# A change to a kernel

A Trainium2 kernel in raw Bass. Each change is traced through the code before it is run; then its result is given, and at the end why.

## The inputs

From the reference program:

~~~python
D_MODEL = 1024
BATCH = 1
SEQ = 512
DEPTH = 2
POOL_WIDTH = D_MODEL // 4
FOURIER_WIDTH = D_MODEL // 4
ATTN_WIDTH = D_MODEL // 2
POOL_WINDOWS = (2, 4, 8, 16)
N_POOL_GROUPS = len(POOL_WINDOWS)
POOL_GROUP_DIM = POOL_WIDTH // N_POOL_GROUPS
N_FOURIER_GROUPS = 4
FOURIER_GROUP_DIM = FOURIER_WIDTH // N_FOURIER_GROUPS
ATTN_HEADS = 4
ATTN_HEAD_DIM = ATTN_WIDTH // (2 * ATTN_HEADS)
ATTN_V_DIM = 2 * ATTN_HEAD_DIM
Q_BLOCK = 128
D_FF = 2816
IN_COLS = POOL_WIDTH + FOURIER_WIDTH + 3 * ATTN_WIDTH
NORM_EPS = 1e-6
HEAD_DIM = 64
N_HEADS_MOBA = 6
N_HEADS_DIL = 6
N_HEADS_MEM = 4
D_MOBA = N_HEADS_MOBA * HEAD_DIM
D_DIL = N_HEADS_DIL * HEAD_DIM
D_MEM = N_HEADS_MEM * HEAD_DIM
D_MIX = D_MOBA + D_DIL + D_MEM
D_IN = 4 * D_MOBA + 4 * D_DIL + 2 * D_MEM
N_MEM = 256
MOBA_BLOCK = 256
MOBA_TOPK = 3
MOBA_Q_CHUNK = 32
DIL_PATTERNS = ((128, 1), (512, 4), (2048, 16))
ROPE_THETA = 10000.0
EPS = 1e-6
_drawn_inputs = setup_inputs
def setup_inputs(seed=0):
    out = dict(first_inputs(seed))
    for name, value in second_inputs(seed + 1).items():
        if name != "x":
            out[name + "_2"] = value
    return out
def setup_inputs(seed=0):
    import zlib
    import numpy as np
    out = dict(_drawn_inputs(seed))
    spreads = {}
    factors = {'mem_2': 2.718, 'norm_g_2': 8.0, 'mem_norm_g_2': 8.0, 'qk_g_2': 8.0}
    for name, (base, spread) in spreads.items():
        noise = np.random.default_rng([zlib.crc32(name.encode()), seed]).standard_normal(out[name].shape)
        drawn = base * np.exp(spread * noise) if base else spread * noise
        out[name] = __import__('jax').numpy.asarray(drawn.astype(out[name].dtype))
    for name, factor in factors.items():
        out[name] = (out[name] * factor).astype(out[name].dtype)
    return out
~~~

## The kernel

This version passes the check below. Parts that the changes do not touch are left out, as marked.

~~~python
from contextlib import ExitStack
import math
import numpy as np
import concourse.bass as bass
from concourse import mybir
F32 = mybir.dt.float32
F32R = mybir.dt.float32r
ALU = mybir.AluOpType
ACT = mybir.ActivationFunctionType
AX_X = mybir.AxisListType.X
P = 128
D = 1024
T = 512
KB = D // P
TB = T // P
LAYERS = 2
# ... lines 17 to 26 left out
OUT_PANELS = 4
LAYER1_PANELS = 2 * FFN_PANELS + MIX_PANELS + OUT_PANELS
GROUPS = 8
LAYER2_PANELS = 2 * GROUPS + OUT_PANELS
BASE2 = LAYERS * LAYER1_PANELS
# ... lines 32 to 43 left out
G_NORM, G_MEM, G_QK, NV2 = 0, 8, 16, 32
# ... lines 45 to 58 left out
NORMED = ("a", "f", "q", "k", "v")
# ... lines 60 to 63 left out
STEPS = 8
MEM_UNITS = 2 * TB
GROUP_PAIRS = GROUPS - 2
UNITS2 = MEM_UNITS + GROUP_PAIRS * TB
class Stage:
    def __init__(self, l, gi, branch):
        self.l, self.gi, self.branch = l, gi, branch
        self.memory = branch is None
        self.last = gi == GROUPS - 1
        if self.memory:
            self.every, self.widths = 1, [256] * MEM_UNITS
            self.u0, self.outs0 = UNITS2 * l, GROUPS * l
        else:
            self.every, self.widths = 2, [P * (b + 1) for b in range(TB)]
            self.u0 = UNITS2 * l + MEM_UNITS + TB * (gi - 2)
            self.outs0 = GROUPS * l + gi
# ... lines 80 to 84 left out
def lagged(here, before, s, lag):
    i = s - lag
    stage = here if i >= 0 else before
    i %= STEPS
    if stage is None or s - lag >= STEPS or i % stage.every:
        return None
    return stage, i // stage.every
def ends_group(u):
    return u % TB == TB - 1
def run_stages(l, step, producer, last=None, tail=None):
# ... lines 95 to 101 stand in the diff
    for s in range(LAG_Y):
        step(None, before, s, tail)
def shape_constants():
    i = np.arange(P)
    consts = np.zeros((P, NC), np.float64)
    consts[:, C_ID * P:(C_ID + 1) * P] = np.eye(P)
# ... lines 108 to 111 left out
    lag = i[:, None] + (T - P) - np.arange(TOE)[None]
    dist = np.abs(lag)
    causal = np.where(lag >= 0, 0.0, MASKED)
    count = ((lag <= 128).astype(int) + (lag % 4 == 0) + (lag % 16 == 0)) * (lag >= 0)
    dilated = np.where(count > 0, np.log(np.maximum(count, 1)), MASKED)
    t = np.arange(T)
    recip = np.zeros((P, 2, T))
    for g, w in enumerate(WINDOWS):
        cnt = np.minimum(t + w - 1 - w // 2 + 1, T) - np.maximum(t - w // 2, 0)
        recip[64 * (g % 2):64 * (g % 2) + 64, g // 2] = 1.0 / cnt
    inv = (10000.0 ** (-np.arange(32, dtype=np.float32) / np.float32(32))).astype(np.float32)
    ang = (t.astype(np.float32)[:, None] * inv[None]).astype(np.float32).astype(np.float64)
    sign = np.where(i % 64 < 32, -1.0, 1.0)[:, None]
    rope = np.stack([np.cos(ang).T[i % 32], sign * np.sin(ang).T[i % 32]], 1)
    c64 = 2 * np.pi * np.outer(np.arange(64), np.arange(64)) / 64
    chan = np.zeros((P, 2, P))
    for g in range(2):
        s = slice(64 * g, 64 * g + 64)
        chan[s, 0, s] = np.cos(c64) / 8
        chan[s, 1, s] = np.sin(c64) / 8
    cs = 2 * np.pi * (np.outer(t, t) % T) / T
    seq = np.stack([np.cos(cs), -np.sin(cs)]) / math.sqrt(T)
# ... lines 134 to 141 left out
def build(nc, x, mem, stream, vecs1, vecs2, final_g, lamv, consts, dist, masks, recip, rope, out):
    ctx = ExitStack()
    with ctx:
# ... lines 145 to 149 left out
        h_hi = sb("h_hi", [P, KB, T], F32R)
        h_lo = sb("h_lo", [P, KB, T], F32R)
# ... lines 152 to 156 left out
        v2_all = sb("v2_all", [P, LAYERS * NV2])
# ... lines 158 to 162 left out
        scale2 = sb("scale2", [P, T])
        eps2 = sb("eps2", [P, T])
        sq = sb("sq", [P, 2, T])
# ... lines 166 to 168 left out
        hraw = sb("hraw", [P, 2, T])
# ... lines 170 to 215 left out
        rope_sb = sb("rope_sb", [P, 2, T], F32, two)
# ... lines 217 to 222 left out
        xs = sb("xs", [P, 2, T], F32, two)
# ... lines 224 to 237 left out
        ps = ctx.enter_context(nc.psum_tensor("ps", [P, 8, 512], F32))
# ... lines 239 to 244 left out
        lo_split = sem("lo_split")
        panel_done = sem("panel_done")
# ... lines 247 to 259 left out
        gate_raw = sem("gate_raw")
# ... lines 261 to 290 left out
        chunk_ready = sem("chunk_ready")
        hn_in = sem("hn_in")
        hn_mm = sem("hn_mm")
        hn_ms = sem("hn_ms")
        hn_rot = sem("hn_rot")
        xs_ready = sem("xs_ready")
        turned = sem("turned")
        hn_guess = sem("hn_guess")
        hn_out = sem("hn_out")
        v_in = sem("v_in")
# ... lines 301 to 303 left out
        g_in = sem("g_in")
# ... lines 305 to 313 left out
        def _(sp):
# ... lines 315 to 322 left out
            def turn(l, gi, j):
                rot = 12 * l + 2 * (gi - 2) + j
                sp.wait_ge(xs_ready, rot + 1)
                if rot:
                    sp.wait_ge(hn_rot, rot)
                for i in range(4):
                    o, n = 32 * i, 32 * (i ^ 1)
                    sp.dma_start(hraw[o:o + 32, 1, :], xs[n:n + 32, j, :]).then_inc(turned, 16)
# ... lines 331 to 352 left out
        def _(pe):
            def three(dst, l_hi, l_lo, r_hi, r_lo, first, last):
                pe.matmul(dst, l_hi, r_hi, start=first, stop=False)
                pe.matmul(dst, l_hi, r_lo, start=False, stop=False)
                return pe.matmul(dst, l_lo, r_hi, start=False, stop=last)
            def panel(p):
                pe.wait_ge(lo_split, p + 1)
            def first_panel(n, p, s):
# ... lines 361 to 368 left out
                mm.then_inc(panel_done, 1)
                pe.wait_ge(square_sum, n + 1)
                pe.matmul(ps[:, SUM_BANK, :], const(C_MEAN), sq[:, 0, :], start=True, stop=True).then_inc(mean_ready, 1)
            def up(p, c, s):
# ... lines 373 to 378 left out
                mm.then_inc(panel_done, 1)
            def down(p, d, s, F, first=False, last=False):
# ... lines 381 to 391 left out
                mm.then_inc(panel_done, 1)
# ... lines 393 to 411 left out
            def project_out(p0, odd, ready, order=range(KB), begun=(0, 0, 0, 0)):
                for j in range(OUT_PANELS):
# ... lines 414 to 421 left out
                    mm.then_inc(panel_done, 1)
# ... lines 423 to 426 left out
            def mixer1(l, n, p0):
                lo0 = NU * l
                def finish(i, mm):
                    mm.then_inc(unit_ready if MIX_UNITS[i][3] is None else panel_done, 1)
# ... lines 431 to 464 left out
                for e in range(2):
# ... lines 466 to 474 left out
                    if e == 0:
                        mm.then_inc(panel_done, 1)
                i += 2
                for j in range(2):
# ... lines 479 to 490 left out
                    if j == 0:
                        mm.then_inc(panel_done, 1)
# ... lines 493 to 551 left out
            def chunk_slices(s):
                return [t[:, s, :].rearrange("p (k g n) -> p k g n", k=KB, g=2) for t in (w_hi, w_lo)]
            def mem_chunk(c, p, act_hi, act_lo, width):
# ... lines 555 to 560 left out
                mm.then_inc(panel_done if c % 2 else chunk_ready, 1)
            def head_mean(G, j, width):
                pe.wait_ge(hn_in, 2 * G + j + 1)
# ... lines 564 to 591 left out
            def attention_step(here, before, s, produce):
                unit = lagged(here, before, s, 0)
                if unit:
                    stage, u = unit
                    if s == 0 and not here.memory:
                        pe.wait_ge(hn_out, GROUPS * here.l + here.gi + 1)
                    if u and stage.memory:
                        pe.wait_ge(t_exp, stage.u0 + u)
                    elif not stage.memory:
                        pe.wait_ge(t_exp if u == 0 and before.memory else t_max, stage.u0 + u)
                    scores(stage, u).then_inc(t_scores, 1)
                unit = lagged(here, before, s, LAG_OUT)
                if unit and ends_group(unit[1]):
                    stage, u = unit
                    pe.wait_ge(t_tlo, stage.u0 + u + 1)
                    if not stage.memory:
                        pe.wait_ge(v_tlo, 7 * stage.l + stage.gi)
                    elif u >= TB:
                        pe.wait_ge(t_y, stage.outs0 + 1)
                    outputs(stage, u).then_inc(t_o, 1)
                unit = lagged(here, before, s, LAG_TR)
                if unit:
                    stage, u = unit
                    pe.wait_ge(t_att, stage.u0 + u + 1)
                    if not stage.memory:
                        pe.wait_ge(t_tlo, stage.u0 + u)
                    elif u >= 2:
                        pe.wait_ge(t_tlo, stage.u0 + u - 1)
                    for h in range(2):
                        for kb in range(stage.widths[u] // P):
                            if stage.memory:
                                n = 256 * h + P * kb
                                dst, src = ps[:, 2 + u % 2, n:n + P], att2[:, h, 256 * (u % 2) + P * kb:256 * (u % 2) + P * kb + P]
                            else:
# ... lines 626 to 667 stand in the diff
            def stack2(l):
                n = 3 * LAYERS + l
                p0 = BASE2 + LAYER2_PANELS * l
                g0 = GROUPS * l
                pe.wait_ge(memh_ready, 8 * (l + 1))
                for c in range(4):
# ... lines 674 to 678 left out
                mem_chunk(0, p0 + 2, h_hi, h_lo, T)
# ... lines 680 to 684 left out
                mem_chunk(1, p0 + 2, h_hi, h_lo, T)
                pe.wait_ge(hn_ms, 2 * g0 + 2)
                head_mean(g0 + 1, 0, T)
                pe.wait_ge(v_in, 7 * l + 1)
                mem_chunk(2, p0 + 2, h_hi, h_lo, T)
                head_mean(g0 + 1, 1, T)
                pe.wait_ge(scale_in, l + 1)
                for c in range(2):
                    for tb in range(2):
                        mm = pe.transpose(ps[:, 4, 256 * tb + P * c:256 * tb + P * c + P],
# ... lines 695 to 700 stand in the diff
                    if s > 3:
                        return
                    g = s // 2
                    if s == 0:
                        panel(p0 + 2 * GROUPS)
                        pe.wait_ge(t_max, UNITS2 * (l + 1))
# ... lines 707 to 709 left out
                def beside_last(s):
                    if s == 2:
                        panel(p0 + 2 * GROUPS + 1)
# ... lines 713 to 716 left out
                run_stages(l, attention_step, producer, beside_last, tail)
                project_out(p0 + 2 * GROUPS, 0, lambda i: pe.wait_ge(y_ready, 8 * l + i + 1), Y_ORDER,
                            (KB - 1, STEPS - 2, 0, 0))
            pe.wait_ge(in_small, 16 * 5)
            pe.wait_ge(lam_in, 1)
            pe.matmul(ps[:, 7, 0:4], newt[0:64, 0, 0:P], hraw[0:64, 0, 0:4],
# ... lines 723 to 732 left out
        def _(act):
            def split(p, s):
                act.wait_ge(raw_ready[s], 8 * (p - s) + 16)
                for half in range(2):
                    c = slice(PANEL // 2 * half, PANEL // 2 * (half + 1))
                    act.activation(w_hi[:, s, c], raw[:, s, c], ACT.Copy).then_inc(hi_split, 1)
            def split_after(p, s):
                act.wait_ge(panel_done, p + 1)
                split(p + 2, s)
            def guesses(src, width, done):
# ... lines 743 to 746 left out
                act.activation(newt[:, 0, w], guess[:, 0, w], ACT.Square).then_inc(done, 1)
            def pair_guesses(width):
# ... lines 749 to 751 left out
                act.activation(newt[:, :, w], guess[:, :, w], ACT.Square).then_inc(hn_guess, 1)
            def gain1(l, at):
                return v1_all[:, NV1 * l + at:NV1 * l + at + KB]
            def gained(n, gain, last_panel=None, odd=0, h_used=False):
                def square(i):
                    slot = (sq[:, 0, :], sq[:, 1, :], hraw[:, 0, :], hraw[:, 1, :],
                            ps[:, 4, :], ps[:, 6, :], ps[:, 7, :], ps[:, 5, :])[i]
                    act.activation(slot, x_sb[:, DONE_ORDER[i], :], ACT.Square).then_inc(square_ready, 1)
                def high(i):
                    m = DONE_ORDER[i]
                    act.activation(h_hi[:, m, :], x_sb[:, m, :], ACT.Copy,
                                   scale=gain[:, m:m + 1]).then_inc(h_hi_ready, 1)
                if h_used:
# ... lines 765 to 767 left out
                    act.wait_ge(panel_done, last_panel + 1)
# ... lines 769 to 779 left out
            def gained2(n, gain, last_panel, h_used):
                def square(i):
                    act.activation(y[:, i, :], x_sb[:, DONE_ORDER[i], :], ACT.Square).then_inc(square_ready, 1)
                def high(i):
                    m = DONE_ORDER[i]
                    act.activation(h_hi[:, m, :], x_sb[:, m, :], ACT.Copy,
                                   scale=gain[:, m:m + 1]).then_inc(h_hi_ready, 1)
# ... lines 787 to 797 left out
            def feed_forward(F, p0, odd, before_two=False):
                def two_silu(i):
                    for e in range(2):
                        split_after(p0 + 2 * i + e, (odd + e) % 2)
                        act.wait_ge(gate_in, FB * F + 2 * i + e + 1)
                        act.activation(hraw[:, e, :], hraw[:, e, :], ACT.Silu).then_inc(silu_ready, 1)
                if F == 0:
                    two_silu(0)
                    act.wait_ge(in_two, 16)
                    act.activation(mem_sqs[:], mem_sb[:], ACT.Square).then_inc(mem_sq, 1)
# ... lines 808 to 813 left out
                    act.activation(newt[:, 1, 0:256], guess[:, 1, 0:256], ACT.Square).then_inc(mem_guess, 1)
# ... lines 815 to 817 left out
                for d in range(DOWN_PANELS - 1):
                    split_after(pd + d, (odd + d) % 2)
                    if before_two and d == 7:
                        load_memory()
                        act.dma_start(mask[:].rearrange("p a n -> p (a n)"), masks).then_inc(in_two, 16)
                        act.dma_start(rope_sb[:].rearrange("p a n -> p (a n)"), rope).then_inc(in_two, 16)
            def mixer1(l, p0):
                act.dma_start(dist_sb[:], dist).then_inc(in_mix, 16)
                act.dma_start(rec_sb[:].rearrange("p a n -> p (a n)"), recip).then_inc(in_mix, 16)
                for i, (kind, c, bank, ends) in enumerate(MIX_UNITS):
# ... lines 828 to 837 left out
                    else:
                        act.wait_ge(panel_done, p0 + ends + 1)
                    src, scale = hraw[:, i % 2, :] if kind in NORMED else ps[:, bank, :], 1.0
# ... lines 841 to 854 left out
                    else:
                        dst, scale = h_hi[:, c, :], gain1(l, G_POOL)[:, c:c + 1]
                    act.activation(dst, src, ACT.Copy, scale=scale).then_inc(unit_hi, 1)
                    if (kind, c) == ("pool", 1):
                        split_after(p0 + ends, (ends + 1) % 2)
                def head_bias(h):
                    if h >= 2:
                        act.wait_ge(s_max, UNITS1 * l + TB * (h - 1))
                    act.activation(bias[:, h % 2, :], dist_sb[:], ACT.Copy, scale=-SLOPES[h]).then_inc(bias_ready, 1)
# ... lines 864 to 867 left out
                for s in range(UNITS1 + 7):
                    if s >= 6 and (s - 6) % TB == TB - 1 and s - 6 < UNITS1:
                        h = (s - 6) // TB
                        act.wait_ge(s_o, 2 * (HEADS1 * l + h + 1))
                        act.activation(sq[:, 0, :], ps[:, 6 + h % 2, :], ACT.Square).then_inc(s_osq, 1)
# ... lines 873 to 884 left out
                    if 3 <= s <= UNITS1 + 2:
# ... lines 886 to 890 left out
                        act.activation(at_hi[:, :, P * b:P * b + P],
                                       ps[:, 4 + u % 2, :].rearrange("p (k n) -> p k n", k=TB),
                                       ACT.Copy).then_inc(s_thi, 1)
                for j in range(OUT_PANELS - 1):
                    split_after(p0 + MIX_PANELS + j, (j + 1) % 2)
            def head_norm_in(j, bank, width, gain):
                w = slice(0, width)
                g = v2_all[:, bass.ds(gain, 1)]
                act.activation(xs[:, j, w], ps[:, bank, w], ACT.Copy, scale=g)
                act.activation(sq[:, j, w], ps[:, bank, w], ACT.Square).then_inc(hn_in, 1)
            def mean_square(i, j, bank, width):
# ... lines 902 to 918 stand in the diff
                unit = lagged(here, before, s, LAG_TR)
                if unit:
                    stage, u = unit
                    b, kbs = u % TB, stage.widths[u] // P
                    act.wait_ge(t_tr, stage.u0 + u + 1)
                    if b == 0 and (u or not stage.memory):
                        act.wait_ge(t_o, stage.outs0 + u // TB)
                    if stage.memory:
# ... lines 927 to 929 left out
                    act.activation(pt_hi[:, :, 0:kbs, P * b:P * b + P], src, ACT.Copy).then_inc(t_thi, 1)
                unit = lagged(here, before, s, 0)
                if unit:
                    stage, u = unit
                    act.wait_ge(t_max, stage.u0 + u + 1)
                    for h in range(2):
                        if stage.memory:
                            w, src = slice(256 * (u % 2), 256 * (u % 2) + 256), ps[:, h, 0:256]
                        else:
                            w = slice(0, stage.widths[u])
                            src = prob2[:, h, w]
# ... lines 941 to 978 stand in the diff
                if l == 0:
                    gained2(3 * LAYERS, fin_g2, p0 - 1, False)
                else:
                    gained2(3 * LAYERS + l, v2_all[:, NV2 * l + G_NORM:NV2 * l + G_NORM + KB], p0 - 1, True)
                qk = NV2 * l + G_QK
                act.wait_ge(panel_done, p0 + 1)
                split(p0 + 2, 0)
                head_norm_in(0, 0, 256, qk)
                head_norm_in(1, 1, 256, qk + 1)
                act.wait_ge(chunk_ready, 2 * g0 + 2)
                act.activation(hraw[:, 0, 0:256], ps[:, 2, 0:256], ACT.Copy)
                act.wait_ge(panel_done, p0 + 2)
                act.activation(hraw[:, 1, 0:256], ps[:, 3, 0:256], ACT.Copy).then_inc(v_in, 1)
                split(p0 + 3, 1)
# ... lines 993 to 996 left out
                act.wait_ge(chunk_ready, 2 * g0 + 3)
                act.wait_ge(hn_out, g0 + 1)
# ... lines 999 to 1003 left out
                act.activation(y[:, 2:4 - l, :], att2[:, n, :], ACT.Square).then_inc(scale_guess, 1)
                act.wait_ge(panel_done, p0 + 3)
                head_norm_in(1, 1, T, qk + 3)
                split(p0 + 4, 0)
                act.wait_ge(hn_ms, 2 * g0 + 4)
                pair_guesses(T)
                act.wait_ge(v_tr, 7 * l + 1)
                for h in range(2):
                    ins = act.activation(
                        vm_hi[:, :, :, h, 64 * h:64 * h + 64],
                        ps[:, 4, :].rearrange("p (t c n) -> p t c n", t=2, c=2)[:, :, :, 64 * h:64 * h + 64], ACT.Copy)
# ... lines 1015 to 1020 stand in the diff
            def load_memory():
                act.dma_start(memn[:].rearrange("p k n -> p (k n)"), mem).then_inc(in_two, 16)
            act.dma_start(x_sb[:].rearrange("p k n -> p (k n)"), x).then_inc(in_x, 16)
            for dst, src in ((cst, consts), (v1_all, vecs1), (v2_all, vecs2), (fin_g, final_g)):
                act.dma_start(dst[:], src).then_inc(in_small, 16)
            act.dma_start(hraw[0:64, 1, 0:8], lamv).then_inc(in_small, 16)
            act.dma_start(mem_sb[:].rearrange("p k n -> p (k n)"), mem).then_inc(in_two, 16)
            for s in range(2):
                split(s, s)
            act.wait_ge(lam_mm, 1)
            act.activation(hraw[:, 1, 8:12], ps[:, 7, 0:4], ACT.Exp).then_inc(lam_exp, 1)
# ... lines 1032 to 1047 left out
        def _(dve):
# ... lines 1049 to 1064 left out
            def add_squares(n):
# ... lines 1066 to 1072 left out
                dve.tensor_tensor(sq[:, 0, :], ps[:, 7, :], sq[:, 0, :], ALU.add).then_inc(square_sum, 1)
            def add_squares2(n, weighted):
                def add(out, i, acc, w):
# ... lines 1076 to 1079 left out
                for i, m in enumerate(DONE_ORDER):
# ... lines 1081 to 1085 left out
                    else:
                        last = i == KB - 1
# ... lines 1088 to 1092 left out
            def update(done, scale, n=None, gain=None, lag=1):
                for i in range(KB + lag):
                    if i < KB:
                        m = DONE_ORDER[i]
                        dve.wait_ge(*done(i))
                        dve.scalar_tensor_tensor(out=x_sb[:, m, :], in0=ps[:, m, :], scalar=scale, in1=x_sb[:, m, :],
                                                 op0=ALU.mult, op1=ALU.add).then_inc(x_ready, 1)
# ... lines 1100 to 1103 left out
            def feed_forward(n, F, p0, o0, next_n, next_gain):
                dve.wait_ge(guess_ready, n + 1)
                newton(T)
                def two_gated(i):
                    for e in range(2):
                        dve.wait_ge(panel_done, p0 + 2 * i + e + 1)
                        c = bass.ds(2 * i + e, 1)
                        dve.tensor_tensor(hraw[:, e, :], ps[:, 2 * e, :], rstd, ALU.mult).then_inc(gate_in, 1)
                        dve.tensor_tensor(sq[:, e, :], ps[:, 2 * e + 1, :], rstd, ALU.mult).then_inc(gate_up_out, 1)
# ... lines 1113 to 1118 left out
                        remainder(hid_lo[:, c, :], sq[:, e:e + 1, :], hid_hi[:, c, :]).then_inc(hid_ready, 1)
                if n == 0:
# ... lines 1121 to 1126 left out
                    dve.tensor_tensor(mem_sqs[:, 0, 0:256], mem_sqs[:, 0, 0:256], mem_sqs[:, 0, 256:512],
                                      ALU.add).then_inc(mem_sq, 1)
# ... lines 1129 to 1152 left out
            def pool_block(l, c):
# ... lines 1154 to 1178 left out
                remainder(m_lo[:, c, :], hraw[:, c, :], m_hi[:, c, :]).then_inc(pooled, 1)
            def mixer1(l, n, p0):
# ... lines 1181 to 1186 left out
                for i, (kind, c, bank, ends) in enumerate(MIX_UNITS):
# ... lines 1188 to 1194 left out
                    if kind in NORMED:
                        if ends is None:
                            dve.wait_ge(unit_ready, READY1 * l + READY_BEFORE[i + 1])
                        else:
                            dve.wait_ge(panel_done, p0 + ends + 1)
# ... lines 1200 to 1230 left out
                for s in range(UNITS1 + 8):
# ... lines 1232 to 1245 left out
                    if 1 <= s <= UNITS1:
# ... lines 1247 to 1255 left out
                        dve.scalar_tensor_tensor(out=att1[:, u % 2, :], in0=prob1[:, u % 2, 1, :],
                                                 scalar=rsum[:, u % 2, 1:2], in1=att1[:, u % 2, :],
                                                 op0=ALU.mult, op1=ALU.add).then_inc(s_att, 1)
# ... lines 1259 to 1264 left out
                    if s >= 8 and (s - 8) % TB == TB - 1 and s - 8 < UNITS1:
# ... lines 1266 to 1273 left out
                        remainder(h_lo[:, 4 + h, :], hraw[:, 0, :], h_hi[:, 4 + h, :]).then_inc(s_y, 1)
                project_out(p0 + MIX_PANELS, 18 * l + KB - 1, n + 1, v1_all[:, NV1 * l + G_FFN2:NV1 * l + G_FFN2 + KB])
            def head_norm(G, width, scales):
                dve.wait_ge(hn_guess, G + 1)
# ... lines 1278 to 1283 left out
            def head_split(width, dst_hi, dst_lo):
# ... lines 1285 to 1287 left out
                remainder(dst_lo[:, :, w], xs[:, :, w], dst_hi[:, :, w]).then_inc(hn_out, 1)
            def attention_step(here, before, s, produce):
                unit = lagged(here, before, s, 0)
                if unit:
# ... lines 1292 to 1296 left out
                    else:
                        dve.wait_ge(t_att, stage.u0 + u - (u == 0 and before.memory))
# ... lines 1299 to 1304 left out
                if here and here.memory and s == 0:
                    dve.wait_ge(panel_done, BASE2 + LAYER2_PANELS * here.l + 4)
                    for c in range(2):
                        ins = dve.tensor_tensor(y[:, 6 + c, :], ps[:, 2 + c, :], scale2[:], ALU.mult)
                    ins.then_inc(gate_raw, 1)
                if here and s == STEPS - 1 and not here.last:
                    head_split(T, qk_hi, qk_lo)
                unit = lagged(here, before, s, LAG_ATT)
                if unit:
                    stage, u = unit
                    o = 256 * (u % 2) if stage.memory else 0
                    w = slice(o, o + stage.widths[u])
                    dve.wait_ge(t_exp, stage.u0 + u + 1)
                    if not stage.memory:
                        dve.wait_ge(t_tr, stage.u0 + u)
                    elif u >= 2:
# ... lines 1321 to 1326 left out
                unit = lagged(here, before, s, LAG_TR)
                if unit:
# ... lines 1329 to 1331 left out
                    if stage.memory:
                        src = ps[:, 2 + u % 2, :].rearrange("p (h k n) -> p h k n", h=2, k=2)
                    else:
                        src = ps[:, 2:4, 0:P * kbs].rearrange("p h (k n) -> p h k n", k=kbs)
                    remainder(pt_lo[:, :, 0:kbs, q], src, pt_hi[:, :, 0:kbs, q]).then_inc(t_tlo, 1)
                unit = lagged(here, before, s, LAG_Y)
                if unit and ends_group(unit[1]):
                    stage, u = unit
# ... lines 1340 to 1346 stand in the diff
                        ins = remainder(vp_lo[:, :, h, c], ps[:, 5, :].rearrange("p (t n) -> p t n", t=TB)[:, :, c],
                                        vp_hi[:, :, h, c])
                    ins.then_inc(v_tlo, 1)
                if here and here.l == 0 and here.gi in (2, 3) and s % 2:
                    k = TB * (here.gi - 2) + s // 2
                    dve.scalar_tensor_tensor(out=x_sb[:, k, :], in0=x_sb[:, k, :], scalar=fin_g[:, k:k + 1],
# ... lines 1353 to 1378 stand in the diff
                for k in range(KB):
                    g = v2_all[:, bass.ds(NV2 * l + G_MEM + k, 1)]
                    dve.tensor_scalar(mh_hi[:, k, :], memn[:, k, :], g, None, ALU.mult)
                    dve.drain()
                    dve.scalar_tensor_tensor(out=mh_lo[:, k, :], in0=memn[:, k, :], scalar=g,
                                             in1=mh_hi[:, k, :].bitcast(F32), op0=ALU.mult,
                                             op1=ALU.subtract).then_inc(memh_ready, 1)
            def stack2(l):
                n = 3 * LAYERS + l
                p0 = BASE2 + LAYER2_PANELS * l
                g0 = GROUPS * l
# ... lines 1390 to 1393 left out
                if l == 0:
                    dve.tensor_scalar(prob2[:, 1, :], ps[:, 6, :], EPS, None, ALU.add)
                    dve.drain()
                    dve.scalar_tensor_tensor(out=prob2[:, 0, :], in0=prob2[:, 1, :], scalar=EPS, in1=ps[:, 4, :],
                                             op0=ALU.mult, op1=ALU.add).then_inc(scale_in, 1)
                else:
                    dve.tensor_scalar(prob2[:, 0, :], ps[:, 6, :], EPS, None, ALU.add).then_inc(scale_in, 1)
# ... lines 1401 to 1403 left out
                head_ms(2 * g0 + 2, 0, 5)
# ... lines 1405 to 1425 left out
                def split_y(i):
                    k = Y_ORDER[i]
                    dve.drain()
                    if i == 0:
                        dve.wait_ge(panel_done, p0 + 2 * GROUPS)
                    dve.tensor_copy(h_hi[:, k, :], y[:, k, :])
                    dve.drain()
                    remainder(h_lo[:, k, :], y[:, k, :], h_hi[:, k, :]).then_inc(y_ready, 1)
# ... lines 1434 to 1438 left out
                if l + 1 < LAYERS:
                    dve.wait_ge(t_o, GROUPS * (l + 1))
# ... lines 1441 to 1450 left out
            dve.tensor_tensor(hraw[0:64, 0, 0:4], hraw[0:64, 1, 0:4], hraw[0:64, 1, 4:8], ALU.mult).then_inc(lam_in, 1)
# ... lines 1452 to 1461 left out
            dve.tensor_tensor(fin_g2[:], fin_g[:], v2_all[:, G_NORM:G_NORM + KB], ALU.mult).then_inc(gains_ready, 1)
# ... lines 1463 to 1481 left out
def blocks(w, cols):
    r, n = w.shape
    return w.reshape(r // P, P, n // cols, cols).transpose(2, 1, 0, 3).reshape(n // cols, P, -1)
def weight_stream(inp, const):
    out = np.zeros((ALL_PANELS + SPARE_PANELS, P, PANEL), np.float32)
    at = 0
    def put(panels):
        nonlocal at
        out[at:at + len(panels), :, :panels.shape[2]] = panels
        at += len(panels)
    def feed_forward(gate, up, down):
        both = np.stack([gate.reshape(D, FB, P), up.reshape(D, FB, P)], 2).reshape(D, 2 * FF)
        put(blocks(both, 2 * P))
        put(down.reshape(DOWN_PANELS, 2, P, D).transpose(0, 2, 1, 3).reshape(DOWN_PANELS, P, PANEL))
    def out_blocks(w):
        put(blocks(w.reshape(D, KB, P)[:, DONE_ORDER].reshape(D, D), 2 * P))
    for l in range(LAYERS):
        feed_forward(inp["ffn1_w_gate"][l], inp["ffn1_w_up"][l], inp["ffn1_w_down"][l])
        w_in = blocks(inp["w_in"][l], 2 * P)
        put(w_in[:4])
        put(const["chan"][None])
        put(w_in[4:6])
        put(const["seq"])
        put(inp["w_in"][l][:, 1536:].reshape(2, KB // 2, P, 512).transpose(0, 2, 1, 3).reshape(2, P, PANEL))
        four = inp["fourier_w"][l].reshape(2, P, 2 * P).transpose(1, 0, 2).reshape(P, 4 * P)
        pool = np.zeros((P, 2, P), np.float32)
# ... lines 1508 to 1510 left out
        put(np.concatenate([four, pool.reshape(P, 2 * P)], 1)[None])
        out_blocks(inp["w_out"][l])
        feed_forward(inp["ffn2_w_gate"][l], inp["ffn2_w_up"][l], inp["ffn2_w_down"][l])
    for l in range(LAYERS):
        w = inp["w_in_2"][l]
        put(blocks(inp["w_mem_kv_2"][l], 2 * P))
        put(blocks(w[:, 3072:3584], 2 * P))
# ... lines 1518 to 1524 stand in the diff
def columns(v):
    return v.reshape(-1, P).T
def kernel(**inputs):
    import concourse.bacc as bacc
    from concourse.bass_utils import run_bass_kernel_spmd as run
    inp = {k: np.asarray(v) for k, v in inputs.items()}
    const = shape_constants()
    start = [0.8 - 0.6 * math.exp(-0.3 * l) for l in range(LAYERS)]
    f = np.float32
    vecs1 = [np.concatenate([
        columns(inp["ffn1_norm"][l]), columns(inp["mix_norm"][l]), columns(inp["ffn2_norm"][l]),
        columns(inp["pool_scale"][l]), columns(inp["attn_head_norm"][l]),
        np.full((P, 1), 1.0 - start[l], f), np.full((P, 1), start[l], f)], 1) for l in range(LAYERS)]
    vecs2 = [np.concatenate([
        columns(inp["norm_g_2"][l]), columns(inp["mem_norm_g_2"][l]),
        np.concatenate([inp["qk_g_2"][l][[5, 5, 4, 4] + 3 * [0, 1] + 3 * [2, 3]].T] * 2, 0)], 1) for l in range(LAYERS)]
    lamv = np.stack([inp[n][l] for a in "qk" for l in range(LAYERS) for n in (f"lam_{a}1", f"lam_{a}2")], 1)
    feature_major = lambda a: a[0].T.reshape(KB, P, -1).transpose(1, 0, 2).reshape(P, -1)
    arrays = {
        "x": feature_major(inp["x"]), "mem": feature_major(inp["mem_2"]),
        "stream": weight_stream(inp, const),
        "vecs1": np.concatenate(vecs1, 1), "vecs2": np.concatenate(vecs2, 1),
# ... lines 1547 to 1550 left out
    arrays = {k: np.ascontiguousarray(v) for k, v in arrays.items()}
# ... lines 1552 to 1560 left out
~~~

## The check

Each version is built for the chip and then run in the instruction-level simulator with its race detector on. The run must end, and the outputs must be finite and agree with the reference within bounds. A version can fail by a data race, a semaphore race, a deadlock, NaN or inf, wrong values, a read of memory that it has not written, or a refusal by the build. The simulator fills memory that was never written with NaN and refuses most reads of bytes that still belong to an earlier tile.

## Change 1, to the kernel above

~~~diff
--- before.py
+++ after.py
@@ -95,7 +95,7 @@
     before = None
     for gi in range(1, GROUPS):
         here = Stage(l, gi, None if gi == 1 else (gi - 2) // 3)
-        produce = producer(l, gi + 1) if gi + 1 < GROUPS else last
+        produce = producer(l, gi) if gi + 1 < GROUPS else last
         for s in range(STEPS):
             step(here, before, s, produce)
         before = here
@@ -626,42 +626,54 @@
                                 dst, src = ps[:, 2 + h, P * kb:P * kb + P], att2[:, h, P * kb:P * kb + P]
                             mm = pe.transpose(dst, src, const(C_ID))
                     mm.then_inc(t_tr, 1)
-                if here and not here.memory and s == 5:
+                if produce:
+                    produce(s)
+                if here and not here.memory and s == 3:
                     pe.wait_ge(v_in, 7 * here.l + here.gi)
                     pe.wait_ge(t_y, GROUPS * here.l + here.gi)
                     for tb in range(TB):
                         mm = pe.transpose(ps[:, 5, P * tb:P * tb + P],
                                           hraw[:, 0, P * tb:P * tb + P], const(C_ID))
                     mm.then_inc(v_tr, 1)
-                if produce:
-                    produce(s)
+            def pieces(p, c, bank, ks):
+                if c == 0 and 0 in ks:
+                    panel(p)
+                w = chunk_slices(p % 2)
+                for k in ks:
+                    mm = three(ps[:, bank, :], w[0][:, k, c, :], w[1][:, k, c, :],
+                               h_hi[:, k, :], h_lo[:, k, :], k == 0, k == KB - 1)
+                if KB - 1 in ks:
+                    mm.then_inc(panel_done if c else chunk_ready, 1)
             def producer(l, gi):
-                G = GROUPS * l + gi
-                p = BASE2 + LAYER2_PANELS * l + 2 * gi
+                base = BASE2 + LAYER2_PANELS * l
+                G = GROUPS * l + gi + 1
+                p_gv = base + 2 * (gi + 1) + 1
+                p_qk = base + 2 * (gi + 2)
+                more = gi + 2 < GROUPS
+                halves = [range(KB // 2), range(KB // 2, KB)]
+                quarters = [range(KB // 4 * i, KB // 4 * (i + 1)) for i in range(4)]
                 def mean(j):
                     pe.matmul(ps[:, 7, :], const(C_HALF), sq[:, j, :], start=True, stop=True).then_inc(hn_mm, 1)
                 def step(s):
-                    c = s // 2
-                    if s == 0:
-                        pe.wait_ge(v_in, 7 * l + gi - 1)
-                    if s == 4:
-                        pe.wait_ge(hn_in, 2 * G + 1)
-                    if s == 6:
-                        pe.wait_ge(hn_ms, 2 * G + 2)
-                    if s % 4 == 0:
-                        panel(p + s // 4)
-                    w = chunk_slices(c // 2)
-                    for k in range(4 * (s % 2), 4 * (s % 2) + 4):
-                        mm = three(ps[:, (4, 6, 4, 7)[c], :], w[0][:, k, c % 2, :], w[1][:, k, c % 2, :],
-                                   h_hi[:, k, :], h_lo[:, k, :], k == 0, k == KB - 1)
-                    if s % 2:
-                        mm.then_inc(panel_done if c % 2 else chunk_ready, 1)
+                    if gi == 1 and s == 0:
+                        pieces(p_gv - 1, 1, 4, range(KB))
+                    if s == 0 and not more:
+                        pe.wait_ge(xs_ready, 12 * l + 2 * (gi - 1) + 1)
                     if s == 2:
-                        pe.wait_ge(hn_in, 2 * G + 1)
-                        pe.wait_ge(gate_raw, 7 * l + gi - 1)
+                        pe.wait_ge(hn_in, 2 * G + 2)
+                    if not more:
+                        pieces(p_gv, s // 4, (6, 4)[s // 4], quarters[s % 4])
+                    elif s < 4:
+                        pieces(p_gv, s // 2, (7, 4)[s // 2], halves[s % 2])
+                    else:
+                        if s == 6:
+                            pe.wait_ge(v_in, 7 * l + gi + 1)
+                        pieces(p_qk, s // 2 - 2, (6, 4)[s // 2 - 2], halves[s % 2])
+                    if s == 2:
+                        if more:
+                            pe.wait_ge(gate_raw, 7 * l + gi + 1)
                         mean(0)
-                    if s == 4:
-                        pe.wait_ge(hn_in, 2 * G + 2)
+                    if s == 3:
                         pe.wait_ge(hn_ms, 2 * G + 1)
                         mean(1)
                 return step
@@ -695,6 +707,7 @@
                                           hraw[:, c, P * tb:P * tb + P], const(C_ID))
                 mm.then_inc(v_tr, 1)
                 mem_chunk(3, p0 + 2, h_hi, h_lo, T)
+                pieces(p0 + 4, 0, 6, range(KB))
                 pe.wait_ge(hn_out, g0 + 2)
                 pe.wait_ge(v_tlo, 7 * l + 1)
                 def tail(s):
@@ -902,17 +915,25 @@
                 w = slice(0, width)
                 act.wait_ge(hn_mm, i + 1)
                 act.activation(ms[:, j, w], ps[:, bank, w], ACT.Identity, bias=eps).then_inc(hn_ms, 1)
-            def gates_out(beside):
-                p = BASE2 + LAYER2_PANELS * beside.l + 2 * (beside.gi + 1)
-                act.wait_ge(panel_done, p + 2)
-                split(p + 3, 1)
-                act.wait_ge(gate_raw, 7 * beside.l + beside.gi + 1)
-                c = beside.gi - 1
-                gate = y[:, c, :] if isinstance(c, int) else y[:, bass.ds(c, 1), :]
-                act.activation(gate, gate, ACT.Silu).then_inc(g_in, 1)
+            def query_out(l, gi):
+                G = GROUPS * l + gi
+                act.wait_ge(chunk_ready, 2 * G + 1)
+                act.activation(sq[:, 0, :], ps[:, 6, :], ACT.Square).then_inc(hn_in, 1)
+                act.wait_ge(hn_out, G)
+                act.activation(xs[:, 0, :], ps[:, 6, :], ACT.Copy,
+                               scale=v2_all[:, bass.ds(NV2 * l + G_QK + 2 * gi, 1)]).then_inc(xs_ready, 1)
+            def key_out(l, gi):
+                p = BASE2 + LAYER2_PANELS * l + 2 * gi
+                act.wait_ge(panel_done, p + 1)
+                act.activation(xs[:, 1, :], ps[:, 4, :], ACT.Copy,
+                               scale=v2_all[:, bass.ds(NV2 * l + G_QK + 2 * gi + 1, 1)]).then_inc(xs_ready, 1)
+                act.activation(sq[:, 1, :], ps[:, 4, :], ACT.Square).then_inc(hn_in, 1)
+                split(p + 2, 0)
+            def second_split(l, gi):
+                p = BASE2 + LAYER2_PANELS * l + 2 * gi + 1
+                act.wait_ge(panel_done, p + 1)
+                split(p + 2, 1)
             def attention_step(here, before, s, produce):
-                if produce:
-                    produce(s)
                 if here and here.memory and s == 3:
                     act.wait_ge(gate_raw, 7 * here.l + 1)
                     act.activation(y[:, 6:8, :], y[:, 6:8, :], ACT.Silu).then_inc(g_in, 1)
@@ -941,38 +962,29 @@
                         ins = act.activation(prob2[:, h, w], src, ACT.Exp, bias=nmx[:, u % 2, h:h + 1],
                                              accum_out=ssum[:, u % 2, h:h + 1])
                     ins.then_inc(t_exp, 1)
-                if produce and s == 4:
-                    produce(s, True)
-                if here and not here.memory and s == 5:
+                if here and not here.last and s == 0:
+                    key_out(here.l, here.gi + 1)
+                if here and here.last and s == 0:
+                    second_split(here.l, here.gi)
+                if here and not here.memory and s == 4:
                     act.wait_ge(v_tr, 7 * here.l + here.gi)
                     for h in range(2):
                         c = slice(64 * h, 64 * h + 64)
                         ins = act.activation(vp_hi[:, :, h, c], ps[:, 5, :].rearrange("p (t n) -> p t n", t=TB)[:, :, c],
                                              ACT.Copy)
                     ins.then_inc(v_thi, 1)
+                if here and here.gi + 2 < GROUPS and s == 4:
+                    second_split(here.l, here.gi + 1)
                 if here and s == 5 and not here.last:
                     act.wait_ge(hn_ms, 2 * (GROUPS * here.l + here.gi + 1) + 2)
                     pair_guesses(T)
-                if here and s == STEPS - 1 and not here.last:
-                    gates_out(here)
+                    act.wait_ge(gate_raw, 7 * here.l + here.gi + 1)
+                    gate = y[:, here.gi - 1, :]
+                    act.activation(gate, gate, ACT.Silu).then_inc(g_in, 1)
+                if here and here.gi + 2 < GROUPS and s == STEPS - 1:
+                    query_out(here.l, here.gi + 2)
             def producer(l, gi):
-                G = GROUPS * l + gi
-                p = BASE2 + LAYER2_PANELS * l + 2 * gi
-                def turn(j):
-                    g = v2_all[:, bass.ds(NV2 * l + G_QK + 2 * gi + j, 1)]
-                    act.activation(xs[:, j, :], ps[:, 4 + 2 * j, :], ACT.Copy, scale=g).then_inc(xs_ready, 1)
-                    act.activation(sq[:, j, :], ps[:, 4 + 2 * j, :], ACT.Square).then_inc(hn_in, 1)
-                def step(s, spare=False):
-                    if s == 2:
-                        act.wait_ge(chunk_ready, 2 * G + 1)
-                        act.wait_ge(hn_out, G)
-                        turn(0)
-                    if s == 4 and spare:
-                        split(p + 2, 0)
-                    elif s == 4:
-                        act.wait_ge(panel_done, p + 1)
-                        turn(1)
-                return step
+                return None
             def stack2(l):
                 p0 = BASE2 + LAYER2_PANELS * l
                 g0 = GROUPS * l
@@ -1015,6 +1027,7 @@
                 ins.then_inc(v_thi, 1)
                 act.wait_ge(panel_done, p0 + 4)
                 split(p0 + 5, 1)
+                query_out(l, 2)
                 run_stages(l, attention_step, producer)
                 for j in range(OUT_PANELS - (l + 1 < LAYERS)):
                     split_after(p0 + 2 * GROUPS + j, j % 2)
@@ -1340,7 +1353,7 @@
                     c = 6 + u // TB if stage.memory else stage.gi - 2
                     dve.wait_ge(t_o, stage.outs0 + u // TB + 1)
                     dve.tensor_tensor(y[:, c, :], y[:, c, :], ps[:, 5, :], ALU.mult).then_inc(t_y, 1)
-                if here and not here.memory and s == 5:
+                if here and not here.memory and s == 4:
                     dve.wait_ge(v_thi, 7 * here.l + here.gi)
                     for h in range(2):
                         c = slice(64 * h, 64 * h + 64)
@@ -1353,26 +1366,34 @@
                                              in1=y[:, 5, :], op0=ALU.mult, op1=ALU.mult)
                 if produce:
                     produce(s)
-                if here and s == STEPS - 1 and not here.last:
-                    dve.wait_ge(panel_done, BASE2 + LAYER2_PANELS * here.l + 2 * (here.gi + 1) + 2)
-                    dve.tensor_tensor(y[:, here.gi - 1, :], ps[:, 7, :], scale2[:], ALU.mult).then_inc(gate_raw, 1)
             def head_ms(i, j, bank):
                 dve.wait_ge(hn_mm, i + 1)
                 dve.tensor_tensor(ms[:, j, :], ps[:, bank, :], eps2[:], ALU.add).then_inc(hn_ms, 1)
             def producer(l, gi):
-                G = GROUPS * l + gi
+                G = GROUPS * l + gi + 1
+                p_gv = BASE2 + LAYER2_PANELS * l + 2 * (gi + 1) + 1
+                more = gi + 2 < GROUPS
+                def rotate(j):
+                    dve.wait_ge(turned, 64 * (12 * l + 2 * (gi - 1) + j + 1))
+                    dve.tensor_tensor(xs[:, j, :], xs[:, j, :], rope_sb[:, 0, :], ALU.mult)
+                    dve.tensor_tensor(hraw[:, 1, :], hraw[:, 1, :], rope_sb[:, 1, :], ALU.mult)
+                    dve.drain()
+                    dve.tensor_tensor(xs[:, j, :], xs[:, j, :], hraw[:, 1, :], ALU.add).then_inc(hn_rot, 1)
                 def step(s):
-                    if s in (3, 5):
-                        j = (s - 3) // 2
-                        head_ms(2 * G + j, j, 7)
-                        dve.wait_ge(turned, 64 * (12 * l + 2 * (gi - 2) + j + 1))
-                        dve.tensor_tensor(xs[:, j, :], xs[:, j, :], rope_sb[:, 0, :], ALU.mult)
-                        dve.tensor_tensor(hraw[:, 1, :], hraw[:, 1, :], rope_sb[:, 1, :], ALU.mult)
-                        dve.drain()
-                        dve.tensor_tensor(xs[:, j, :], xs[:, j, :], hraw[:, 1, :], ALU.add).then_inc(hn_rot, 1)
+                    if s == 1:
+                        rotate(0)
+                    if s == (2 if more else 4):
+                        dve.wait_ge(chunk_ready, 2 * G + 2)
+                        dve.tensor_tensor(y[:, gi - 1, :], ps[:, 7 if more else 6, :], scale2[:], ALU.mult).then_inc(gate_raw, 1)
+                    if s == 3:
+                        head_ms(2 * G, 0, 7)
+                        rotate(1)
+                    if s == 4:
+                        head_ms(2 * G + 1, 1, 7)
+                    if s == (4 if more else STEPS - 1):
+                        dve.wait_ge(panel_done, p_gv + 1)
+                        dve.tensor_tensor(hraw[:, 0, :], ps[:, 4, :], scale2[:], ALU.mult).then_inc(v_in, 1)
                     if s == 6:
-                        dve.wait_ge(chunk_ready, 2 * G + 2)
-                        dve.tensor_tensor(hraw[:, 0, :], ps[:, 4, :], scale2[:], ALU.mult).then_inc(v_in, 1)
                         head_norm(G, T, (0.125, 1.0))
                 return step
             def memory_norm(l):
@@ -1518,7 +1539,7 @@
         for branch in range(2):
             for j in range(3):
                 q, k, v, g = (w[:, 1536 * branch + 384 * i + P * j:][:, :P] for i in range(4))
-                put(blocks(np.concatenate([q, k, v, g], 1), 2 * P))
+                put(blocks(np.concatenate([q, k, g, v], 1), 2 * P))
         out_blocks(inp["w_out_2"][l])
     assert at == ALL_PANELS
     return out
~~~

### Trace

1. Hunks, in order.
 - `run_stages`: `producer(l, gi)`, one lower than before.
 - PE step: `produce(s)` now precedes the v transposes (bank 5, `v_in`, `t_y`, `v_tr`), which move from s 5 to s 3.
 - PE `pieces` and `producer`: banks 4, 6, 7; `chunk_ready`, `panel_done`, `hn_in`, `hn_mm`, `hn_ms`, `gate_raw`, `xs_ready`, `v_in`.
 - PE `stack2`: `pieces(p0 + 4, 0, 6, range(KB))`.
 - ACT: `query_out`, `key_out`, `second_split`, gate Silu at s 5, v copy at s 4; `xs`, `sq`, slots 0 and 1.
 - ACT `stack2`: `query_out(l, 2)`.
 - DVE: v remainder at s 4; the producer writes `y`, `hraw[:, 0]`, `ms`, `xs`.
 - Host: q,k,v,g becomes q,k,g,v.

2. Panels. Group g owns panels 2g (q,k) and 2g+1 (g,v). In step gi=1, `p_gv` = p0+5 and `p_qk` = p0+6. The p0+4 q half runs in `stack2` and its k half in `pieces(p_gv - 1, 1, 4, range(KB))`. At gi=5, `p_qk` = p0+14; at gi=6, `p_gv` = p0+15 in quarters. Each panel appears once, in order. Slot `p % 2` matches the old slots, since BASE2 and LAYER2_PANELS=20 are even. Host order gives c=0 gate and c=1 v, which DVE reads that way.

3. Semaphore totals. With g0=8l, mem_chunks leave `chunk_ready` at 2g0+4, and q of group 2 makes 2g0+5. `query_out(l,2)` waits 2(g0+2)+1 = 2g0+5. The gate makes 2g0+6, and DVE waits 2G+2 = 2g0+6. The next q makes 2g0+7, the wait at ACT s 7. `gate_raw`: memory gives 7l+1, step gi=1 gives 7l+2; PE and ACT wait 7l+gi+1 = 7l+2. At gi=6 it is 7l+7. `v_in` counts the same way. All agree.

4. Splits. ACT order is split(p0+4), split(p0+5), query 2, key 2, split(p0+6) in `key_out`, split(p0+7) in `second_split(l,2)`. Key 7 splits p0+16, and gi=7 s 0 splits p0+17. No panel is missed. Does each wait for its slot to be free? `key_out` waits panel_done p+1 for slot 0, `second_split` waits p+1 for slot 1. Closed.

5. Bank 6 in `stack2`. Is it still being read? DVE reads `ps[:, 6, :]` before `scale_in`, and PE waits `scale_in` l+1 earlier. The T-wide `head_mean` bank for j=1 is in omitted lines, so its choice is not visible; it is issued before the `scale_in` wait, while bank 6 may still be read. Open only as far as those lines.

6. Bank 7, middle trip gi=3. At s 0 PE writes the gate there. The last reader is `head_ms(2G+1, 1, 7)` of the previous step at DVE s 4. PE waits `hn_out` GROUPS*l+gi+1 at s 0, set by DVE at s 7. For gi=1 `pe.wait_ge(hn_out, g0 + 2)` stands before `run_stages`. The gate is read by DVE at s 2, and mean(0) waits `gate_raw`. mean(1) waits `hn_ms` 2G+1. Closed.

7. Bank 4. k is written at s 6 and 7, after `v_in` 7l+gi+1, so DVE has read v. ACT reads k in `key_out` and then increments `hn_in` to 2G+2; PE waits exactly that at s 2 before v overwrites it. At gi=1 s 0, the earlier contents are the memory v transposes, covered by `v_tlo` 7l+1. Bank 6: q is read by Square then Copy, both before the key Square in ACT's FIFO, so `hn_in` 2G+2 covers the write at s 4. At gi=6 the gate goes to bank 6 at s 0, after `xs_ready` 12l+11, which is the Copy of query 7.

8. `sq` and `xs`. Does the early Square in `query_out`, before the `hn_out` wait, overwrite `sq[:, 0]` under mean(0)? ACT has already waited `hn_ms` 2G+2 at s 5, after both means. In `stack2` it waited 2*g0+4. `xs[:, 0]` is rewritten only after `hn_out` G: g0+2 in `stack2`, g0+3 at step 1 s 7, where DVE's `head_split` produces it. `xs[:, 1]` follows in ACT order.

9. Turns. Group gi+1 uses rot = 12l+2(gi-1)+j; DVE waits 64*(rot+1), matching four DMAs of 16. With `hraw[:, 1]` single, `turn` waits `hn_rot` rot before overwriting. The first turn of a layer writes `hraw[:, 1]` after `xs_ready`, and ACT waited `v_tr` first, so the memory v transposes are finished. Rotation precedes `head_norm` at s 6.

10. SP order. Could SP hold a panel load behind a turn that now depends on ACT passing its split? `key_out` at s 0 splits panel 2g+2, while key turn needs rotate(0) at DVE s 1. If the load of 2g+2 stood after the key turn, ACT could block before supplying DVE. That loop order is left out. The load's slot frees with the split of 2g, before query g. This remains a hidden hang risk.

11. `hraw[:, 0]` and v. At s 4 DVE overwrites `hraw[:, 0]`. The PE transposes read it at s 3; ACT waits `v_tr`, and DVE waits `v_thi` 7l+gi earlier in the same step. Closed. For gi=7, v is written at gi=6 s 7 and read at s 3 of the last step, after `v_in` 7l+7.

12. The `t_y` wait at s 3. At gi=2 PE waits t_y 8l+2, the second memory product, which DVE makes at s = LAG_Y-1. For LAG_Y=4, DVE reaches it at s 3 before its produce, needing `t_o` from PE's earlier outputs: it passes. For LAG_Y=5 it would fall at DVE s 4, behind the max of u=2, whose scores PE issues only at s 4: a cycle. The lags are left out. With LAG_ATT=1, the `t_max` that ACT's exp(u) waits for covers reuse of the two `prob2` halves and `ssum`. PE outputs stand before transposes and wait for `t_tlo`, so LAG_OUT exceeds LAG_TR. 1,2,3,4 satisfies the printed order, though `if s > 3: return` in `tail` leaves a larger LAG_Y possible.

13. Mid-step waits. PE at s 2 waits `gate_raw`, given at DVE s 2 after scores and transposes PE has already issued. DVE s 3 waits mean(0) of s 2. PE s 3 waits `hn_ms` from DVE s 3. DVE s 4 waits mean(1) and panel_done of PE s 3. ACT s 5 waits DVE s 4. PE s 6 waits DVE s 4. No cycle among these.

14. `y` and the last stage. Gates go to y[0..5]. `y[:, 5]`, still read as a scale at gi 2 and 3, is overwritten only at gi=6. Silu at s 5 precedes the product in a later step. Bank 4's v at gi=6 s 7 is read before DVE's max at gi=7 s 0, and PE's scores at s 2 wait `t_max`, so any bank used by `beside_last` from s 2 is clear.

15. Weighing. Every printed count, bank and slot closes. The riskiest new access is the gate write to bank 7 at s 0, closed by PE's `hn_out` wait. What remains is a hang through the hidden LAG_Y or the SP load order, then the unseen mean bank. The forecast is a pass, with deadlock the main alternative.

Verdict before the run: it passes the check (chance of passing: 69 in 100).

### Result

The version passed the check. It also gave the right result on a Trainium2 chip.

## Why change 1 passed

A near version failed with a data race:

~~~text
PsumBankConflict: PSUM bank conflict (core 0): PE WRITE(ps) and the earlier Activation READ(ps) both use PSUM bank 6, partitions 0-31, and nothing orders them: the earlier instruction is Activation instruction #922 and engine PE is only synchronized with Activation instructions through #920.
Prior Instruction I-10431 : ACT Activation wait:S[hn_out]>=7 out=[dt.float32@xs_set:[[1024, 128], [1, 512]]] in=[dt.float32@ps_set+3072:[[4096, 128], [1, 512]], 0, dt.float32@v2_all_set+30:[[64, 128], [1, 1]], 0] func=ActivationFunctionType.Copy  update:S[xs_ready]++1
[cut]
~~~

From that version to this one:

~~~diff
--- before.py
+++ after.py
@@ -658,4 +658,6 @@
                     if gi == 1 and s == 0:
                         pieces(p_gv - 1, 1, 4, range(KB))
+                    if s == 0 and not more:
+                        pe.wait_ge(xs_ready, 12 * l + 2 * (gi - 1) + 1)
                     if s == 2:
                         pe.wait_ge(hn_in, 2 * G + 2)
~~~

The easiest break is at `gi == 6`, s 0. There `pieces(p_gv, s // 4, (6, 4)[s // 4], quarters[s % 4])` starts group 7's gate in bank 6, while ACT's `query_out(l, 7)` may still be copying group 7's query out of it. That copy follows `act.wait_ge(hn_out, G)`. PE's own `hn_out` wait, for `GROUPS * here.l + here.gi + 1`, is met by the same increment (7 for l = 0), so it releases both engines and orders neither.

`pe.wait_ge(xs_ready, 12 * l + 2 * (gi - 1) + 1)` closes it: five earlier groups give 10 increments, and group 7's query Copy is number 12l+11.

The near version lacks that line. Its message names PE's write against Activation #922, the Copy with `wait:S[hn_out]>=7`, `update:S[xs_ready]++1` and input `ps_set+3072`, the start of bank 6. In steps 1 to 5 bank 6 is first written at s 4, after `hn_in` 2G+2 at s 2; that key Square follows the query Copy in ACT's strict FIFO.

The rule comes from the message and the Trainium skill's PSUM page: two engines on one bank and quadrant must be ordered, since accesses at the same time raise a collision error on the chip. The near version on a chip: not run.

The trace in hindsight. Step 7 decided it: it found both the general order for bank 6 (`hn_in` 2G+2) and the special one at `gi` = 6, `xs_ready` 12l+11, which recounts correctly. Step 15 named the bank 7 write as riskiest; the near run points to bank 6 instead.

Steps 5, 10 and 12 rested on left-out lines: the bank of the second mean, SP's load order, and the lags. Step 14's "any bank used by `beside_last`" also covers unseen banks; its argument is only about bank 4. The passing run settles the hang doubts of steps 10 and 12, in the simulator and for the chip run made. It shows no race from step 5's bank in the simulator; the omitted lines still hide why.

To carry over. When a change reassigns PSUM banks, find the last read of the old contents for each write, including the special last trip, and check that the writer waits on something that proves that read complete, such as its own increment or that of a later compute instruction of the same engine. A semaphore that merely releases both reader and writer orders neither.
